# A change to a kernel

A Trainium2 kernel in Tile for eight cores. Each change is traced through the code before it is run; then its result is given, and at the end why.

## The inputs

From the reference program:

~~~python
D_MODEL = 1024
BATCH = 1
SEQ = 1024
DEPTH = 1
CHUNK = 64
Q_BLOCK = 128
N_HEADS_ATTN = 8
HEAD_DIM = 64
V_HEAD_DIM = 2 * HEAD_DIM
QK_WIDTH = N_HEADS_ATTN * 2 * HEAD_DIM
ATTN_WIDTH = N_HEADS_ATTN * V_HEAD_DIM
POOL_WINDOWS = (2, 4, 8, 16)
N_POOL_GROUPS = len(POOL_WINDOWS)
POOL_WIDTH = D_MODEL
POOL_GROUP_WIDTH = POOL_WIDTH // N_POOL_GROUPS
N_BRANCHES = 2
IN_WIDTH = 2 * QK_WIDTH + ATTN_WIDTH + POOL_WIDTH + N_BRANCHES * D_MODEL
D_FF = 4 * D_MODEL
NUM_BUCKETS = 32
MAX_DISTANCE = 128
NORM_EPS = 1e-6
SUBLN_EPS = 1e-5
NEG_INF = -1e30
kernel_name = "chunk_causal_diffattn_pool_gated_hybrid"
_drawn_inputs = setup_float32
def setup_float32(seed: int = 0) -> dict:
    key = jax.random.key(0)
    ks = jax.random.split(key, 20)
    f32 = jnp.float32
    nrm = lambda k, shape, s: jax.random.normal(k, shape, f32) * s
    return {
        "x": nrm(ks[0], (BATCH, SEQ, D_MODEL), 1.0),
        "ln_mix_g": 1.0 + nrm(ks[1], (DEPTH, D_MODEL), 0.02),
        "w_in": nrm(ks[2], (DEPTH, D_MODEL, IN_WIDTH), D_MODEL ** -0.5),
        "rel_bias_table": nrm(ks[3], (NUM_BUCKETS, N_HEADS_ATTN), 0.5),
        "lambda_q1": nrm(ks[4], (DEPTH, HEAD_DIM), 0.1),
        "lambda_k1": nrm(ks[5], (DEPTH, HEAD_DIM), 0.1),
        "lambda_q2": nrm(ks[6], (DEPTH, HEAD_DIM), 0.1),
        "lambda_k2": nrm(ks[7], (DEPTH, HEAD_DIM), 0.1),
        "subln_g": 1.0 + nrm(ks[8], (DEPTH, V_HEAD_DIM), 0.02),
        "w_proj_attn": nrm(ks[9], (DEPTH, ATTN_WIDTH, D_MODEL), ATTN_WIDTH ** -0.5),
        "w_pool_grp": nrm(ks[10], (DEPTH, N_POOL_GROUPS, POOL_GROUP_WIDTH, POOL_GROUP_WIDTH), POOL_GROUP_WIDTH ** -0.5),
        "pool_scale": 1.0 + nrm(ks[11], (DEPTH, POOL_WIDTH), 0.02),
        "w_proj_pool": nrm(ks[12], (DEPTH, POOL_WIDTH, D_MODEL), POOL_WIDTH ** -0.5),
        "w_out": nrm(ks[13], (DEPTH, D_MODEL, D_MODEL), D_MODEL ** -0.5),
        "ln_mlp_g": 1.0 + nrm(ks[14], (DEPTH, D_MODEL), 0.02),
        "w_mlp_up": nrm(ks[15], (DEPTH, D_MODEL, D_FF), D_MODEL ** -0.5),
        "w_mlp_down": nrm(ks[16], (DEPTH, D_FF, D_MODEL), D_FF ** -0.5),
        "ln_final_g": 1.0 + nrm(ks[17], (D_MODEL,), 0.02),
    }
def setup_float32(seed=0):
    import zlib
    import numpy as np
    out = dict(_drawn_inputs(seed))
    spreads = {}
    factors = {'ln_mix_g': 2.938,
     'lambda_k1': 4.504,
     'lambda_q2': 4.8,
     'subln_g': 53.491,
     'pool_scale': 17.472,
     'ln_mlp_g': 10.74,
     'ln_final_g': 8.198}
    for name, (base, spread) in spreads.items():
        noise = np.random.default_rng([zlib.crc32(name.encode()), seed]).standard_normal(out[name].shape)
        drawn = base * np.exp(spread * noise) if base else spread * noise
        out[name] = __import__('jax').numpy.asarray(drawn.astype(out[name].dtype))
    for name, factor in factors.items():
        out[name] = (out[name] * factor).astype(out[name].dtype)
    return out
def setup_inputs():
    return {k: jnp.asarray(v).astype(jnp.bfloat16) for k, v in setup_float32(0).items()}
~~~

## The kernel

This version passes the check below.

~~~python
import math
import numpy as np
import ml_dtypes
from concourse import mybir, bass
from concourse.libnrt import PhysicalAddress, get_dma_mask_from_physical, logical_to_physical_core_id
from concourse.kernels.custom_comms.operand import DstId, remote_transfer
BF = mybir.dt.bfloat16
F32 = mybir.dt.float32
ALU = mybir.AluOpType
ACTF = mybir.ActivationFunctionType
AX = mybir.AxisListType
GR = [list(range(8))]
P = 128
EPS = 1e-6
SUB_EPS = 1e-5
LAM_INIT = 0.8 - 0.6 * math.exp(-0.3 * 0)
def input_shard_spec():
    c = ("core_a", "core_b", "hbm")
    return {"rel_bias_table": (None, c)}
def _bucket(rel):
    nb, max_exact = 16, 8
    out = []
    for r in rel:
        n = abs(int(r))
        b = nb if r > 0 else 0
        if n < max_exact:
            out.append(b + n)
        else:
            v = np.log(np.float32(n) / np.float32(max_exact)) / np.float32(math.log(128 / max_exact)) * np.float32(nb - max_exact)
            out.append(b + min(max_exact + int(np.float32(v)), nb - 1))
    return out
def _onehot():
    rel = [n - 255 for n in range(384)]
    m = np.zeros((32, 384), np.float32)
    for n, b in enumerate(_bucket(rel)):
        m[b, n] += 1.0
        m[15, n] -= 1.0
    return m
def _band():
    t = np.zeros((8, 128, 4, 128), np.float32)
    tp, tt = np.meshgrid(np.arange(128), np.arange(128), indexing="ij")
    eye = np.eye(128, dtype=np.float32)
    for c in range(8):
        w = (2, 4, 8, 16)[c // 2]
        inside = (tt - tp >= 0) & (tt - tp < w)
        t[c, :, 0] = inside / w - eye
        t[c, :, 1] = (tt + 128 - tp < w) / w
        first = inside / np.minimum(tt + 1, w) - eye
        hi = first.astype(ml_dtypes.bfloat16).astype(np.float32)
        t[c, :, 2] = hi
        t[c, :, 3] = first - hi
    return t.reshape(8 * 128, 512).astype(ml_dtypes.bfloat16)
def _cores(arm):
    lg = arm.logical
    me = lg % 8
    node4 = arm.node_id_4 & 1
    phys = [logical_to_physical_core_id(lg - me + r, node4, trn_type="TRN2") for r in range(8)]
    return me, phys
def _a2a(tc, cc, sem, src, dst, ranks=range(8), wait=True):
    for arm in tc.SwitchCoreId([mybir.EngineType.Pool], n=256):
        me, phys = _cores(arm)
        masks = {r: get_dma_mask_from_physical(phys[me], phys[r]) for r in ranks}
        taken, tr = 0, []
        for r in sorted(ranks, key=lambda r: bin(masks[r]).count("1")):
            free = masks[r] & ~taken
            eng = [e for e in range(16) if free >> e & 1][:2]
            m = sum(1 << e for e in eng)
            taken |= m
            pa = PhysicalAddress.from_phys(phys[r])
            tr.append(remote_transfer(dst_ids=[DstId(rid=pa.rid, pnc=pa.pnc)], dma_engine_mask=m,
                                      remote_sem=cc.sems[sem].sem, src=src(r), dst=dst[:, me, :]))
        cc.remote_dma_fused(tr, local_sem=cc.sems[-1])
    if wait:
        cc.wait_inc(cc.sems[sem], 16, acquire=[dst[:]])
def _send0(tc, cc, src, dst):
    for arm in tc.SwitchCoreId([mybir.EngineType.Pool], n=256):
        me, phys = _cores(arm)
        m = get_dma_mask_from_physical(phys[me], phys[0])
        eng = [e for e in range(16) if m >> e & 1][:8]
        pa = PhysicalAddress.from_phys(phys[0])
        cc.remote_dma_fused([remote_transfer(dst_ids=[DstId(rid=pa.rid, pnc=pa.pnc)],
                                             dma_engine_mask=sum(1 << e for e in eng),
                                             remote_sem=cc.sems[me].sem, src=src, dst=dst(me))],
                            local_sem=cc.sems[-1])
def _recv0(tc, cc, waits):
    for arm in tc.SwitchCoreId([mybir.EngineType.Pool], n=256):
        me, _ = _cores(arm)
        if me == 0:
            for r, tiles in waits:
                cc.wait_inc(cc.sems[r], 40, acquire=tiles)
def kernel(tc, ins, outs):
    nc = tc.nc
    out = outs[0]
    V, S, G, T, SP = nc.vector, nc.scalar, nc.gpsimd, nc.tensor, nc.sync
    ident_d = nc.inline_tensor(np.eye(128).astype(ml_dtypes.bfloat16), name="c_ident")
    flip_d = nc.inline_tensor(np.ascontiguousarray(np.eye(128)[::-1]).astype(ml_dtypes.bfloat16), name="c_flip")
    oh_d = nc.inline_tensor(_onehot().astype(ml_dtypes.bfloat16), name="c_onehot")
    band_d = nc.inline_tensor(_band(), name="c_band")
    x_d = ins["x"][0]
    win_d = ins["w_in"][0].rearrange("(k p) (s c) -> p k s c", p=P, s=6)
    with tc.sbuf_pool(name="keep", bufs=1) as kp, \
         tc.sbuf_pool(name="wts", bufs=13) as wp, \
         tc.sbuf_pool(name="work", bufs=2) as wk, \
         tc.sbuf_pool(name="small", bufs=4) as sp4, \
         tc.psum_pool(name="ps", bufs=2) as pp, \
         nc.allow_non_contiguous_dma(reason="small strided loads"), \
         nc.allow_low_precision(reason="bf16 operands"), \
         tc.manual_schedule():
        early = tc.sbuf_pool(name="early", bufs=1, side="right")
        ep = early.__enter__()
        xt = [ep.tile([P, 1024], BF, name=f"x{i}") for i in range(8)]
        win = [ep.tile([P, 8, P], BF, name=f"win{s}") for s in range(4)]
        wg = ep.tile([P, 8, 256], BF, name="wg")
        ident = kp.tile([P, P], BF, name="ident")
        flip = kp.tile([P, P], BF, name="flip")
        tmp = [wk.tile([P, 8, P], BF, name="aT") for _ in range(2)]
        rows = tmp[0][0:24, 0, :]
        gfr = tmp[1][0:1, :, :].rearrange("o k p -> o (k p)")
        gall = kp.tile([P, 24], BF, name="gall")
        gallf = kp.tile([P, 24], F32, name="gallf")
        g1, psc, gm = gall[:, 0:8], gall[:, 8:16], gall[:, 16:24]
        g1f, gmf = gallf[:, 0:8], gallf[:, 16:24]
        onesr = tmp[0][0:1, 1, :]
        V.memset(onesr, 1.0)
        tab = kp.tile([32, 1], BF, name="tab")
        oh = ep.tile([32, 384], BF, name="oh")
        for i in range(4):
            SP.dma_start(out=xt[i][:], in_=x_d[i * P:(i + 1) * P, :])
        G.dma_start(out=ident[:], in_=ident_d[:, :])
        G.dma_start(out=tab[:], in_=ins["rel_bias_table"][:, :])
        G.dma_start(out=oh[:], in_=oh_d[:, :])
        G.dma_start(out=flip[:], in_=flip_d[:, :])
        for j, n in enumerate(("ln_mix_g", "pool_scale", "ln_mlp_g")):
            SP.dma_start(out=rows[8 * j:8 * j + 8, :], in_=ins[n][0].rearrange("(k p) -> k p", p=P))
        SP.dma_start(out=gfr, in_=ins["ln_final_g"][:].rearrange("(o c) -> o c", o=1))
        pid = SP.partition_id()
        for s in range(3):
            SP.dma_start(out=win[s][:], in_=win_d[:, :, s, bass.ds(pid * P, P)])
        lamv = ep.tile([P, 4, 64], BF, name="lamv")
        for i, n in enumerate(("lambda_q1", "lambda_k1", "lambda_q2", "lambda_k2")):
            SP.dma_start(out=xt[i + 4][:], in_=x_d[(i + 4) * P:(i + 5) * P, :])
            SP.dma_start(out=lamv[:, i, :], in_=ins[n][0].partition_broadcast(P))
        SP.dma_start(out=win[3][:], in_=win_d[:, :, 3, bass.ds(pid * P, P)])
        warm = wk.tile([P, 1024], BF, name="at")
        V.memset(warm[:], 0.0)
        one = kp.tile([P, 1], F32, name="one")
        V.memset(one[:], 1.0)
        S.activation(out=one[:], in_=one[:], func=ACTF.Exp)
        def heat(n, cols=512):
            wps = pp.tile([P, 512], F32, name="mm")
            for _ in range(n):
                T.matmul(out=wps[:, :cols], lhsT=warm[:, 0:P], rhs=warm[:, :cols], start=True, stop=True)
        heat(12)
        bsb = kp.tile([1, 384], BF, name="bsb")
        hank = kp.tile([P, 256], BF, name="hank")
        bv = bsb[0:1, :]
        hsrc = bass.AP(tensor=bv.tensor, offset=bv.offset, ap=[[bv.ap[0][0], 1], [1, P], [1, 256]])
        def ld_hank():
            bps = pp.tile([P, 384], F32, name="mm")
            T.matmul(out=bps[0:1, :], lhsT=tab[:], rhs=oh[:], start=True, stop=True)
            S.copy(out=bsb[:], in_=bps[0:1, :])
            SP.dma_start(out=hank[:], in_=hsrc)
        mhalf = kp.tile([P, 2], F32, name="mhalf")
        V.memset(mhalf[:], -0.5)
        qz = ep.tile([P, 2, 1024], BF, name="qz")
        V.memset(qz[64:128, 0, :], 0.0)
        V.memset(qz[0:64, 1, :], 0.0)
        hT = ep.tile([P, 8, 1024], BF, name="hT")
        kT = ep.tile([P, 1024], BF, name="kT")
        vt = ep.tile([P, 8, P], BF, name="vt")
        ut = ep.tile([P, 8, P], BF, name="ut")
        ssq = kp.tile([P, 8, 2], F32, name="ssq")
        ms = kp.tile([P, 8], F32, name="ms")
        rs = kp.tile([P, 8], F32, name="rs")
        sqa = wk.tile([P, 1024], BF, name="p0")
        sqv = wk.tile([P, 1024], BF, name="p1")
        def stats(i):
            S.activation(out=sqa[:, 0:512], in_=xt[i][:, 0:512], func=ACTF.Square, scale=1.0 / 32, accum_out=ssq[:, i, 0:1])
            V.scalar_tensor_tensor(out=sqv[:, 0:512], in0=xt[i][:, 512:1024], scalar=1.0 / 1024, in1=xt[i][:, 512:1024], op0=ALU.mult, op1=ALU.mult, accum_out=ssq[:, i, 1:2])
        def rstd(i):
            V.scalar_tensor_tensor(out=ms[:, i:i + 1], in0=ssq[:, i, 0:1], scalar=EPS, in1=ssq[:, i, 1:2], op0=ALU.add, op1=ALU.add)
            G.tensor_tensor(out=rs[:, i:i + 1], in0=ms[:, i:i + 1], in1=mhalf[:, 0:1], op=ALU.pow)
        def scale_x(i):
            V.tensor_scalar(out=xt[i][:], in0=xt[i][:], scalar1=rs[:, i:i + 1], scalar2=None, op0=ALU.mult)
        def trans(i, act):
            tp = pp.tile([P, 8, P], BF, name="S" if i == 3 else "tp")
            for k in range(8):
                T.transpose(out=tp[:, k, :], in_=xt[i][:, k * P:(k + 1) * P], identity=ident[:])
            if act:
                S.copy(out=hT[:, :, i * P:(i + 1) * P], in_=tp[:])
            else:
                V.tensor_copy(out=hT[:, :, i * P:(i + 1) * P], in_=tp[:])
        def fold(eng, w, c, k0=0, k1=8):
            eng.tensor_tensor(out=w[:, k0:k1, :], in0=w[:, k0:k1, :], in1=g1[:, k0:k1].unsqueeze(2).to_broadcast([P, k1 - k0, c]), op=ALU.mult)
        def pj(w, n):
            ps = pp.tile([P, 512], F32, name="mm")
            for k in range(8):
                T.matmul(out=ps[:], lhsT=w[:, k, :], rhs=hT[:, k, n * 512:(n + 1) * 512], start=(k == 0), stop=(k == 7))
            return ps
        def pj_q(n):
            sl = slice(n * 512, (n + 1) * 512)
            ps = pp.tile([P, 512], F32, name="mm")
            for t0 in (0, 256):
                for k in range(8):
                    T.matmul(out=ps[:, t0:t0 + 256], lhsT=win[0][:, k, :], rhs=hT[:, k, t0:t0 + 256], start=(k == 0), stop=(k == 7))
            S.mul(out=qz[0:64, 0, sl], in_=ps[0:64, :], mul=0.125)
            S.mul(out=qz[64:128, 1, sl], in_=ps[64:128, :], mul=0.125)
        def pj_k(n):
            ps = pj(win[1], n)
            S.copy(out=kT[:, n * 512:(n + 1) * 512], in_=ps[:])
        def pj_tok(w, dst, n):
            ps = pp.tile([P, 4, P], F32, name="S")
            for b in range(4):
                t0 = (n * 4 + b) * P
                for k in range(8):
                    T.matmul(out=ps[:, b, :], lhsT=hT[:, k, t0:t0 + P], rhs=w[:, k, :], start=(k == 0), stop=(k == 7))
            S.copy(out=dst[:, n * 4:(n + 1) * 4, :], in_=ps[:])
        stats(0)
        rstd(0)
        stats(1)
        rstd(1)
        scale_x(0)
        stats(2)
        rstd(2)
        scale_x(1)
        stats(3)
        tpg = pp.tile([P, 24], BF, name="tp")
        T.transpose(out=tpg[:], in_=rows, identity=ident[0:24, 0:24])
        S.copy(out=gall[:], in_=tpg[:])
        S.copy(out=gallf[:], in_=tpg[:])
        trans(0, True)
        heat(1)
        rstd(3)
        scale_x(2)
        trans(1, True)
        scale_x(3)
        fold(G, win[0], P, 0, 4)
        for k in range(4, 8):
            S.mul(out=win[0][:, k, :], in_=win[0][:, k, :], mul=g1f[:, k:k + 1])
        gf = kp.tile([P, 1024], BF, name="gf")
        gps = pp.tile([P, 1024], F32, name="S")
        for h in range(2):
            T.matmul(out=gps[:, h * 512:(h + 1) * 512], lhsT=onesr, rhs=gfr[:, h * 512:(h + 1) * 512], start=True, stop=True)
        trans(2, False)
        trans(3, False)
        ld_hank()
        S.copy(out=gf[:], in_=gps[:])
        gsub = kp.tile([P, 1], BF, name="gsub")
        SP.dma_start(out=gsub[:], in_=ins["subln_g"][0].rearrange("(p o) -> p o", o=1))
        SP.dma_start(out=wg[:], in_=ins["w_in"][0].rearrange("(k p) c -> p k c", p=P)[:, :, bass.ds(pid * 256 + 4096, 256)])
        band = ep.tile([P, 4, P], BF, name="band")
        SP.dma_start(out=band[:], in_=band_d[bass.ds(pid * P, P), :].rearrange("p (a t) -> p a t", a=4))
        wgrp = kp.tile([P, 4, 2, 256], BF, name="wgrp")
        SP.dma_start(out=wgrp[:], in_=ins["w_pool_grp"][0].rearrange("g (h p) d -> p g h d", p=P))
        xo = kp.tile([P, 1024], BF, name="xo")
        SP.dma_start(out=xo[:], in_=x_d[bass.ds(7 * P - pid * P, P), :])
        def ld_cols(ap, j):
            return ap.rearrange("(k p) c -> p k c", p=P)[:, :, j * 512:(j + 1) * 512], [8, 512]
        def ld_rows(ap, j):
            return ap.rearrange("(k p) c -> p k c", p=P)[:, j * 4:(j + 1) * 4, :], [4, 1024]
        views = ([ld_cols(ins["w_proj_pool"][0], j) for j in range(2)] + [ld_cols(ins["w_proj_attn"][0], j) for j in range(2)]
                 + [ld_cols(ins["w_out"][0], j) for j in range(2)] + [ld_cols(ins["w_mlp_up"][0], j) for j in range(8)]
                 + [ld_rows(ins["w_mlp_down"][0], j) for j in range(8)])
        big = []
        issued = [0]
        def load(upto):
            first = issued[0]
            for j in range(first, int(2 * upto)):
                view, shape = views[j // 2]
                if j % 2 == 0:
                    big.append(wp.tile([P] + shape, BF, name="big"))
                t, k0, k1 = big[j // 2], (j % 2) * shape[0] // 2, (j % 2 + 1) * shape[0] // 2
                if first and j == first:
                    G.memset(t[:, k0, 0:2], 0.0)
                SP.dma_start(out=t[:, k0:k1, :], in_=view[:, k0:k1, :])
            issued[0] = int(2 * upto)
        load(6.5)
        fold(G, win[1], P, 0, 4)
        fold(V, win[1], P, 4, 8)
        fold(G, win[2], P)
        for i in (4, 5):
            stats(i)
            rstd(i)
        pj_q(0)
        scale_x(4)
        stats(6)
        scale_x(5)
        rstd(6)
        stats(7)
        rstd(7)
        lt = ep.tile([P, 64], F32, name="lt")
        ls = kp.tile([P, 2], F32, name="ls")
        for j in range(2):
            V.scalar_tensor_tensor(out=lt[:], in0=lamv[:, 2 * j, :], scalar=1.0, in1=lamv[:, 2 * j + 1, :], op0=ALU.mult, op1=ALU.mult, accum_out=ls[:, j:j + 1])
        V.memset(hank[64:128, 192:256], -1e30)
        pj_k(0)
        scale_x(6)
        scale_x(7)
        le = kp.tile([P, 2], F32, name="le")
        S.activation(out=le[:], in_=ls[:], func=ACTF.Exp)
        pj_tok(win[2], vt, 0)
        fold(G, win[3], P, 0, 4)
        trans(4, True)
        trans(5, False)
        fold(V, win[3], P, 4, 8)
        fold(G, wg, 256)
        nlam = kp.tile([P, 1], F32, name="nlam")
        V.scalar_tensor_tensor(out=nlam[:], in0=le[:, 1:2], scalar=-LAM_INIT, in1=le[:, 0:1], op0=ALU.add, op1=ALU.subtract)
        gsubf = kp.tile([P, 1], F32, name="gsubf")
        V.tensor_scalar(out=gsubf[:], in0=gsub[:], scalar1=1.0 - LAM_INIT, scalar2=None, op0=ALU.mult)
        srcz = kp.tile([P, 8, P], BF, name="srcz")
        dstz = kp.tile([P, 8, P], BF, name="dstz")
        srcg = [kp.tile([P, 8, P], BF, name=f"srcg{j}") for j in range(2)]
        dstg = [kp.tile([P, 8, P], BF, name=f"dstg{j}") for j in range(2)]
        oT = [kp.tile([P, P], BF, name=f"oT{r}") for r in range(8)]
        def half_T(w, n, evac):
            box = []
            def u0():
                box.append(pp.tile([P, 512], F32, name="mm"))
                for k in range(4):
                    T.matmul(out=box[0][:], lhsT=w[:, k, :], rhs=hT[:, k, n * 512:(n + 1) * 512], start=(k == 0), stop=False)
            def u1():
                for k in range(4, 8):
                    T.matmul(out=box[0][:], lhsT=w[:, k, :], rhs=hT[:, k, n * 512:(n + 1) * 512], start=False, stop=(k == 7))
                return lambda: evac(box[0], n)
            return [(True, u0), (False, u1)]
        def half_tok(w, dst, n):
            box = []
            def part(b0):
                for b in (b0, b0 + 1):
                    t0 = (n * 4 + b) * P
                    for k in range(8):
                        T.matmul(out=box[0][:, b, :], lhsT=hT[:, k, t0:t0 + P], rhs=w[:, k, :], start=(k == 0), stop=(k == 7))
            def u0():
                box.append(pp.tile([P, 4, P], F32, name="mm"))
                part(0)
            def u1():
                part(2)
                return lambda: S.copy(out=dst[:, n * 4:(n + 1) * 4, :], in_=box[0][:])
            return [(True, u0), (False, u1)]
        def ev_q(ps, n):
            sl = slice(n * 512, (n + 1) * 512)
            S.mul(out=qz[0:64, 0, sl], in_=ps[0:64, :], mul=0.125)
            S.mul(out=qz[64:128, 1, sl], in_=ps[64:128, :], mul=0.125)
        def ev_k(ps, n):
            S.copy(out=kT[:, n * 512:(n + 1) * 512], in_=ps[:])
        def ev_g(j):
            def ev(ps, n):
                S.activation(out=srcg[j][:, n * 4:(n + 1) * 4, :], in_=ps[:].rearrange("p (b t) -> p b t", t=P), func=ACTF.Tanh, scale=0.5)
            return ev
        def pj_z(n):
            def u():
                ps = pp.tile([P, 4, P], F32, name="mm")
                for b in range(4):
                    t = n * 4 + b
                    mats = [(t, 2), (t, 3)] if t == 0 else [(t, 0), (t - 1, 1)]
                    for e, (tb, m) in enumerate(mats):
                        T.matmul(out=ps[:, b, :], lhsT=ut[:, tb, :], rhs=band[:, m, :], start=(e == 0), stop=(e == 1))
                return lambda: S.copy(out=srcz[:, n * 4:(n + 1) * 4, :], in_=ps[:])
            return [(True, u)]
        zz = kp.tile([P, 8, P], BF, name="zz")
        def grp(h):
            def u():
                ps = pp.tile([P, 4, P], F32, name="mm")
                for q in range(4):
                    g, d = 2 * h + q // 2, q % 2
                    for e in range(2):
                        T.matmul(out=ps[:, q, :], lhsT=wgrp[:, g, e, d * P:(d + 1) * P], rhs=dstz[:, 2 * g + e, :], start=(e == 0), stop=(e == 1))
                return lambda: V.tensor_tensor(out=zz[:, 4 * h:4 * h + 4, :], in0=ps[:], in1=psc[:, 4 * h:4 * h + 4].unsqueeze(2).to_broadcast([P, 4, P]), op=ALU.mult)
            return [(True, u)]
        def gated(dst, h, ps, r0):
            for j in range(2):
                V.scalar_tensor_tensor(out=dst.rearrange("p (a j) t -> p a j t", j=2)[:, :, j, :], in0=dstg[j][:, r0 + 2 * h:r0 + 2 + 2 * h, :], scalar=1.0,
                                       in1=ps[:].rearrange("p (a j) t -> p a j t", j=2)[:, :, j, :], op0=ALU.add, op1=ALU.mult)
        pmx = {}
        def quarters_P(h):
            def u(b):
                if b == 0:
                    pmx[h] = pp.tile([P, 4, P], F32, name="S" if h else "mm")
                proj_half(big[h], zz, pmx[h], b, b + 1)
            return [lambda b=b: u(b) for b in range(4)]
        def proj_half(w, rhs, ps, b0=0, b1=4):
            for b in range(b0, b1):
                for k in range(8):
                    T.matmul(out=ps[:, b, :], lhsT=w[:, k, b * P:(b + 1) * P], rhs=rhs[:, k, :], start=(k == 0), stop=(k == 7))
        oR = kp.tile([P, 8, P], BF, name="oR")
        coll = tc.collective(replica_groups=GR, shared_outs=[dstz[:], dstg[0][:], dstg[1][:], oR[:]], sems=5)
        cc = coll.__enter__()
        st = {}
        def qk(i, c):
            L = (i + 1) * P
            if i not in st:
                st[i] = dict(nm=sp4.tile([P, 2], F32, name="nm"), l=sp4.tile([P, 2], F32, name="lsum"), p=[None, None], s=[None, None])
            sp = st[i]["s"][c] = pp.tile([P, 1024], F32, name="S")
            b0 = max(0, (i - 1) * P)
            for n0 in range(0, L, 512):
                n1 = min(n0 + 512, L)
                lo, hi = max(n0, b0), n1
                has_b = hi > lo
                T.matmul(out=sp[:, n0:n1], lhsT=qz[:, c, i * P:(i + 1) * P], rhs=kT[:, n0:n1], start=True, stop=not has_b)
                if has_b:
                    h0 = lo - (i - 1) * P
                    T.matmul(out=sp[:, lo:hi], lhsT=flip[:], rhs=hank[:, h0:h0 + hi - lo], start=False, stop=True)
        def mx(i, c):
            s = st[i]
            V.tensor_reduce(out=s["nm"][:, c:c + 1], in_=s["s"][c][:, :(i + 1) * P], op=ALU.max, axis=AX.X, negate=True)
        def ex(i, c):
            s, L = st[i], (i + 1) * P
            s["p"][c] = pt = wk.tile([P, 1024], BF, name=f"p{c}")
            S.activation(out=pt[:, :L], in_=s["s"][c][:, :L], func=ACTF.Exp, bias=s["nm"][:, c:c + 1], accum_out=s["l"][:, c:c + 1])
        def combine(i):
            s, L = st[i], (i + 1) * P
            r1 = sp4.tile([P, 1], F32, name="r1")
            V.reciprocal(out=r1[:], in_=s["l"][:, 1:2])
            sc = sp4.tile([P, 1], F32, name="sc")
            V.scalar_tensor_tensor(out=sc[:], in0=r1[:], scalar=nlam[:], in1=s["l"][:, 0:1], op0=ALU.mult, op1=ALU.mult)
            s["a"] = at = wk.tile([P, 1024], BF, name="at")
            V.scalar_tensor_tensor(out=at[:, :L], in0=s["p"][1][:, :L], scalar=sc[:], in1=s["p"][0][:, :L], op0=ALU.mult, op1=ALU.add)
        def turn(i):
            s = st[i]
            tp = pp.tile([P, 8, P], BF, name="tp")
            for j in range(i + 1):
                T.transpose(out=tp[:, j, :], in_=s["a"][:, j * P:(j + 1) * P], identity=ident[:])
            s["tp"] = tp
        def ev_aT(i):
            s = st[i]
            s["aT"] = aT = wk.tile([P, 8, P], BF, name="aT")
            S.copy(out=aT[:, :i + 1, :], in_=s["tp"][:, :i + 1, :])
        def pv(i):
            s = st[i]
            op = pp.tile([P, P], F32, name="tp")
            for j in range(i + 1):
                T.matmul(out=op[:], lhsT=s["aT"][:, j, :], rhs=vt[:, j, :], start=(j == 0), stop=(j == i))
            s["op"] = op
        def osq(i):
            s = st[i]
            s["oss"] = oss = sp4.tile([P, 1], F32, name="oss")
            oj = wk.tile([P, P], BF, name="oj")
            S.activation(out=oj[:], in_=s["op"][:], func=ACTF.Square, accum_out=oss[:])
        def onrm(*blocks):
            w = len(blocks)
            om = sp4.tile([P, w], F32, name="om")
            for a, i in enumerate(blocks):
                s = st[i]
                e2 = sp4.tile([P, 1], F32, name="e2")
                V.tensor_scalar(out=e2[:], in0=s["l"][:, 0:1], scalar1=s["l"][:, 0:1], scalar2=SUB_EPS, op0=ALU.mult, op1=ALU.mult)
                V.scalar_tensor_tensor(out=om[:, a:a + 1], in0=s["oss"][:], scalar=1.0 / P, in1=e2[:], op0=ALU.mult, op1=ALU.add)
            orr = sp4.tile([P, w], F32, name="orr")
            G.tensor_tensor(out=orr[:], in0=om[:], in1=mhalf[:, 0:w], op=ALU.pow)
            for a, i in enumerate(blocks):
                st[i]["orr"] = orr[:, a:a + 1]
        def onorm(i):
            s = st[i]
            s["on"] = on = sp4.tile([P, P], BF, name="on")
            V.tensor_scalar(out=on[:], in0=s["op"][:], scalar1=s["orr"], scalar2=None, op0=ALU.mult)
        def oturn(i, tag="tp"):
            s = st[i]
            tp2 = pp.tile([P, P], BF, name=tag)
            T.transpose(out=tp2[:], in_=s["on"][:], identity=ident[:])
            s["tp2"] = tp2
        def ev_oT(i):
            S.mul(out=oT[i][:], in_=st[i]["tp2"][:], mul=gsubf[:])
        units = (half_T(win[0], 1, ev_q) + half_T(win[1], 1, ev_k) + pj_z(0) + half_tok(win[3], ut, 1) + half_tok(win[2], vt, 1)
                 + pj_z(1) + half_T(wg[:, :, 0:P], 0, ev_g(0)) + half_T(wg[:, :, 0:P], 1, ev_g(0))
                 + half_T(wg[:, :, P:2 * P], 0, ev_g(1)) + grp(1) + half_T(wg[:, :, P:2 * P], 1, ev_g(1)))
        units.insert(15, grp(0)[0])
        units2 = quarters_P(0) + quarters_P(1)
        def fill2(n):
            for _ in range(n):
                units2.pop(0)()
        pend = []
        def flush(n=0):
            while len(pend) > n:
                pend.pop(0)()
        def fill(n):
            for _ in range(n):
                opens, u = units.pop(0)
                if opens:
                    flush(1)
                e = u()
                if e:
                    pend.append(e)
        order = (1, 2, 3, 7, 6, 5, 4, 0)
        qk(1, 0)
        qk(1, 1)
        mx(1, 0)
        mx(1, 1)
        ex(1, 0)
        ex(1, 1)
        trans(6, True)
        trans(7, False)
        uu = half_tok(win[3], ut, 0)
        uu[0][1]()
        qk(2, 0)
        mx(2, 0)
        pend.append(uu[1][1]())
        ex(2, 0)
        zsrc = lambda r: srcz[:, 7 - r, :]
        for pos, i in enumerate(order[:6]):
            n, n2 = order[pos + 1], order[pos + 2]
            prev = order[pos - 1] if pos > 0 else None
            prev2 = order[pos - 2] if pos > 1 else None
            qk(n, 1)
            if prev2 is not None:
                ev_oT(prev2)
            if i != 5:
                flush()
            if prev is not None:
                pv(prev)
                osq(prev)
            if i == 5:
                fill(1)
            qk(n2, 0)
            combine(i)
            if i == 5:
                _a2a(tc, cc, 1, lambda r: srcg[0][:, 7 - r, :], dstg[0])
                load(9.5)
            if i == 5:
                flush(1)
            if prev is not None:
                onrm(prev)
            mx(n, 1)
            if i == 5:
                flush()
                _a2a(tc, cc, 2, lambda r: srcg[1][:, 7 - r, :], dstg[1], range(4, 8), False)
                load(10)
            if i == 7:
                fill(1)
            turn(i)
            ev_aT(i)
            if i == 6:
                fill(1)
                flush()
            ex(n, 1)
            if prev is not None:
                onorm(prev)
            if i == 7:
                _a2a(tc, cc, 0, zsrc, dstz)
                load(8.5)
            mx(n2, 0)
            ex(n2, 0)
            fill({1: 4, 2: 3, 3: 3, 7: 2, 6: 2, 5: 2}[i])
            if prev is not None:
                oturn(prev)
            flush(0 if i == 5 else 1)
        qk(0, 1)
        ev_oT(6)
        pv(5)
        osq(5)
        _a2a(tc, cc, 3, lambda r: oT[7 - r][:], oR, (6, 5, 4, 1, 0), False)
        combine(4)
        fill(1)
        assert not units
        mx(0, 1)
        onrm(5)
        turn(4)
        ex(0, 1)
        flush()
        ev_aT(4)
        _a2a(tc, cc, 2, lambda r: srcg[1][:, 7 - r, :], dstg[1], range(4))
        load(10.5)
        combine(0)
        onorm(5)
        fill2(2)
        turn(0)
        ev_aT(0)
        pv(4)
        oturn(5, "S")
        pv(0)
        osq(4)
        osq(0)
        ev_oT(5)
        _a2a(tc, cc, 3, lambda r: oT[7 - r][:], oR, (2,), False)
        onrm(4, 0)
        fill2(4)
        onorm(4)
        onorm(0)
        oturn(4, "S")
        ev_oT(4)
        fill2(1)
        oturn(0, "S")
        ev_oT(0)
        fill2(1)
        early.__exit__(None, None, None)
        lpool = tc.sbuf_pool(name="late", bufs=1, side="right", reuse_waits="tile")
        lp = lpool.__enter__()
        m1 = lp.tile([P, 8, P], F32, name="m1")
        _a2a(tc, cc, 3, lambda r: oT[7 - r][:], oR, (3, 7))
        load(22)
        cc.wait_inc(cc.sems[-1], 64, acquire_for_writing=[srcz[:], srcg[0][:], srcg[1][:]] + [t[:] for t in oT], block_collective=True)
        coll.__exit__(None, None, None)
        gated(m1[:, 0:4, :], 0, pmx[0], 4)
        gated(m1[:, 4:8, :], 1, pmx[1], 4)
        m2 = lp.tile([P, 8, P], F32, name="m2")
        mT = lp.tile([P, 8, P], BF, name="mT")
        for h in range(2):
            hs = slice(4 * h, 4 * h + 4)
            ps = pp.tile([P, 4, P], F32, name="mm")
            proj_half(big[2 + h], oR, ps)
            gated(m2[:, hs, :], h, ps, 0)
            V.tensor_tensor(out=mT[:, hs, :], in0=m2[:, hs, :], in1=m1[:, hs, :], op=ALU.add)
        x2 = lp.tile([P, 1024], F32, name="x2")
        x2b = lp.tile([P, 1024], BF, name="x2b")
        ss2 = kp.tile([P, 2], F32, name="ss2")
        h2T = lp.tile([P, 8, P], BF, name="h2T")
        sj = lp.tile([P, 1024], BF, name="sj")
        xp = [pp.tile([P, 256], F32, name="S"), pp.tile([P, 256], F32, name="S"), pp.tile([P, 512], F32, name="mm")]
        xc = [(0, 256), (256, 512), (512, 1024)]
        def wout(q, k0, k1):
            c0, c1 = xc[q]
            for k in range(k0, k1):
                T.matmul(out=xp[q][:], lhsT=mT[:, k, :], rhs=big[4 + c0 // 512][:, k, c0 % 512:c0 % 512 + c1 - c0], start=(k == 0), stop=(k == 7))
        def resid(dst, q, c0, c1):
            o = xc[q][0]
            V.scalar_tensor_tensor(out=dst[:, c0:c1], in0=xp[q][:, c0 - o:c1 - o], scalar=0.5, in1=xo[:, c0:c1], op0=ALU.mult, op1=ALU.add)
        tx = {}
        def x2turn(k0):
            tx[k0] = tp = pp.tile([P, 2, P], BF, name="tp")
            for k in range(2):
                T.transpose(out=tp[:, k, :], in_=x2b[:, (k0 + k) * P:(k0 + k + 1) * P], identity=ident[:])
        def ev_h2(k0, act):
            if act:
                for k in range(2):
                    S.mul(out=h2T[:, k0 + k, :], in_=tx[k0][:, k, :], mul=gmf[:, k0 + k:k0 + k + 1])
            else:
                V.tensor_tensor(out=h2T[:, k0:k0 + 2, :], in0=tx[k0][:], in1=gm[:, k0:k0 + 2].unsqueeze(2).to_broadcast([P, 2, P]), op=ALU.mult)
        for q in range(3):
            wout(q, 0, 4)
        wout(0, 4, 8)
        resid(x2b, 0, 0, 256)
        wout(1, 4, 8)
        resid(x2b, 1, 256, 512)
        wout(2, 4, 5)
        x2turn(0)
        ev_h2(0, True)
        wout(2, 5, 7)
        x2turn(2)
        ev_h2(2, True)
        wout(2, 7, 8)
        resid(x2b, 2, 512, 768)
        resid(x2b, 2, 768, 1024)
        actT = lp.tile([P, 32, P], BF, name="actT")
        def up(f, ps, k0, k1):
            for k in range(k0, k1):
                for b in range(4):
                    T.matmul(out=ps[:, b, :], lhsT=big[6 + f][:, k, b * P:(b + 1) * P], rhs=h2T[:, k, :], start=(k == 0 and b == 0), stop=(k == 7), skip_group_check=True)
        def act(f, ps):
            rl = wk.tile([P, 4, P], F32, name="p0")
            S.activation(out=rl[:], in_=ps[:], func=ACTF.Relu)
            V.tensor_tensor(out=actT[:, f * 4:f * 4 + 4, :], in0=rl[:], in1=rl[:], op=ALU.mult)
        up0 = pp.tile([P, 4, P], F32, name="mm")
        up(0, up0, 0, 2)
        up(0, up0, 2, 3)
        x2turn(4)
        ev_h2(4, False)
        up(0, up0, 3, 4)
        x2turn(6)
        ev_h2(6, True)
        resid(x2, 2, 512, 1024)
        resid(x2, 0, 0, 256)
        resid(x2, 1, 256, 512)
        up(0, up0, 4, 8)
        act(0, up0)
        for f in range(1, 8):
            ps = pp.tile([P, 4, P], F32, name="mm")
            up(f, ps, 0, 8)
            act(f, ps)
            if f == 1:
                for h in range(2):
                    hs = slice(h * 512, (h + 1) * 512)
                    S.activation(out=sj[:, hs], in_=x2[:, hs], func=ACTF.Square, accum_out=ss2[:, h:h + 1])
                sm = kp.tile([P, 1], F32, name="sm")
                V.tensor_tensor(out=sm[:], in0=ss2[:, 0:1], in1=ss2[:, 1:2], op=ALU.add)
                sm2 = kp.tile([P, 1], F32, name="sm2")
                V.tensor_scalar(out=sm2[:], in0=sm[:], scalar1=1.0 / 1024, scalar2=EPS, op0=ALU.mult, op1=ALU.add)
                r2 = kp.tile([P, 1], F32, name="r2")
                V.reciprocal(out=r2[:], in_=sm2[:])
        fin = [lp.tile([P, 1024], BF, name=f"fin{r}") for r in range(8)]
        rr = [lp.tile([P, 1], F32, name=f"rr{r}") for r in range(8)]
        for t in fin + rr:
            G.memset(t[:], 0.0)
        warm1 = kp.tile([P, 1], F32, name="warm1")
        S.activation(out=warm1[:], in_=one[:], func=ACTF.Sqrt)
        yd = [pp.tile([P, 512], F32, name="S") for _ in range(2)]
        yl = [pp.tile([P, P], F32, name="mm") for _ in range(2)]
        pieces = [(yd[0][:], 0, 512), (yd[1][:, 0:256], 512, 768), (yl[0][:], 768, 896), (yl[1][:], 896, 1024)]
        def down(fb, p):
            acc, c0, c1 = pieces[p]
            T.matmul(out=acc, lhsT=actT[:, fb, :], rhs=big[14 + fb // 4][:, fb % 4, c0:c1], start=(fb == 0), stop=(fb == 31))
        for ps, fbs in (((0, 1), range(4)), ((2, 3), range(4)), ((0, 1, 2, 3), range(4, 22))):
            for fb in fbs:
                for p in ps:
                    down(fb, p)
        for p in range(4):
            for fb in range(22, 32):
                down(fb, p)
        x3 = lp.tile([P, 1024], F32, name="x3")
        x3g = lp.tile([P, 1024], BF, name="x3g")
        own = lp.tile([P, 1024], BF, name="own")
        ss3 = kp.tile([P, 5], F32, name="ss3")
        G.memset(ss3[:, 4:5], EPS)
        sm4 = kp.tile([P, 1], F32, name="sm4")
        r3 = kp.tile([P, 1], F32, name="r3")
        with tc.collective(replica_groups=GR, shared_outs=[t[:] for t in fin + rr], sems=9) as cc:
            def x3_piece(p):
                acc, c0, c1 = pieces[p]
                V.scalar_tensor_tensor(out=x3[:, c0:c1], in0=acc, scalar=r2[:], in1=x2[:, c0:c1], op0=ALU.mult, op1=ALU.add)
                S.activation(out=sj[:, c0:c1], in_=x3[:, c0:c1], func=ACTF.Square, scale=1.0 / 32, accum_out=ss3[:, p:p + 1])
            def send_piece(p):
                _, c0, c1 = pieces[p]
                V.tensor_tensor(out=x3g[:, c0:c1], in0=x3[:, c0:c1], in1=gf[:, c0:c1], op=ALU.mult)
                _send0(tc, cc, x3g[:, c0:c1], lambda me: fin[me][:, c0:c1])
            for p in range(2):
                x3_piece(p)
                send_piece(p)
            x3_piece(2)
            x3_piece(3)
            send_piece(2)
            send_piece(3)
            V.tensor_reduce(out=sm4[:], in_=ss3[:], op=ALU.add, axis=AX.X)
            V.reciprocal(out=sm4[:], in_=sm4[:])
            S.activation(out=r3[:], in_=sm4[:], func=ACTF.Sqrt)
            _send0(tc, cc, r3[:], lambda me: rr[me][:])
            for c0 in (0, 512):
                V.tensor_scalar(out=own[:, c0:c0 + 512], in0=x3g[:, c0:c0 + 512], scalar1=r3[:], scalar2=None, op0=ALU.mult)
            _recv0(tc, cc, [(r, [fin[r][:], rr[r][:]]) for r in range(8)])
            cc.wait_inc(cc.sems[-1], 40, acquire_for_writing=[x3g[:, 0:512], x3g[:, 512:768], x3g[:, 768:896], x3g[:, 896:1024], r3[:]], block_collective=True)
        for r in (1, 4, 5, 6, 2, 3, 7):
            for c0, c1 in ((0, 512), (512, 1024)) if r == 1 else ((0, 1024),):
                V.tensor_scalar(out=fin[r][:, c0:c1], in0=fin[r][:, c0:c1], scalar1=rr[r][:], scalar2=None, op0=ALU.mult)
        for arm in tc.SwitchCoreId([mybir.EngineType.SP], n=256):
            if _cores(arm)[0] == 0:
                for r in (0, 1, 4, 5, 6, 2, 3, 7):
                    t = fin[r] if r else own
                    for c0, c1 in ((0, 512), (512, 1024)) if r < 2 else ((0, 1024),):
                        SP.dma_start(out=out[0][(7 - r) * P:(8 - r) * P, c0:c1], in_=t[:, c0:c1])
        lpool.__exit__(None, None, None)
~~~

## The check

Each version is built for the chip and then run in the instruction-level simulator with its race detector on. The run must end, and the outputs must be finite and agree with the reference within bounds. A version can fail by a data race, a semaphore race, a deadlock, NaN or inf, wrong values, a read of memory that it has not written, or a refusal by the build. The simulator fills memory that was never written with NaN and refuses most reads of bytes that still belong to an earlier tile. Tile gives a tile its slot at its first write; tiles of one tag take their slots in the order in which the code first writes them, while other ready work may be reordered; a deadlock over slots is found when the kernel is built. The race detector takes semaphore waits and drains, with what follows from them, as order. Queue order serves between TensorE's matmuls and transposes, except in the row-tile case below; on another engine it does not order a compute instruction's write after an earlier compute instruction's read, whatever the distance. It also counts as data races, when nothing orders them, two engines on one PSUM bank and 32-partition quadrant, reads included; two matmuls from different row tiles of one tiling mode into one bank and quadrant; and two Pool instructions in which different Q7 cores both read or both write the same 16 partitions, the cores being counted from each operand's start partition. A wait on an engine's compute instruction covers its earlier compute instructions. Most reads of SBUF or PSUM bytes last written under another tensor's name are refused, padding included.

## Change 1, to the kernel above

~~~diff
--- before.py
+++ after.py
@@ -72,6 +72,18 @@
         cc.remote_dma_fused(tr, local_sem=cc.sems[-1])
     if wait:
         cc.wait_inc(cc.sems[sem], 16, acquire=[dst[:]])
+def _share4(tc, cc, src, dst):
+    for arm in tc.SwitchCoreId([mybir.EngineType.Pool], n=256):
+        me, phys = _cores(arm)
+        tr = []
+        for j in range(4):
+            r = me // 4 * 4 + j
+            m = 15 << 4 * ((me + j) % 4)
+            assert m & ~get_dma_mask_from_physical(phys[me], phys[r]) == 0
+            pa = PhysicalAddress.from_phys(phys[r])
+            tr.append(remote_transfer(dst_ids=[DstId(rid=pa.rid, pnc=pa.pnc)], dma_engine_mask=m,
+                                      remote_sem=cc.sems[5].sem, src=src, dst=dst[:, 3 - me % 4, :, :]))
+        cc.remote_dma_fused(tr, local_sem=cc.sems[-1])
 def _send0(tc, cc, src, dst):
     for arm in tc.SwitchCoreId([mybir.EngineType.Pool], n=256):
         me, phys = _cores(arm)
@@ -108,7 +120,7 @@
          tc.manual_schedule():
         early = tc.sbuf_pool(name="early", bufs=1, side="right")
         ep = early.__enter__()
-        xt = [ep.tile([P, 1024], BF, name=f"x{i}") for i in range(8)]
+        xt = [ep.tile([P, 1024], BF, name=f"x{i}") for i in range(5)]
         win = [ep.tile([P, 8, P], BF, name=f"win{s}") for s in range(4)]
         wg = ep.tile([P, 8, 256], BF, name="wg")
         ident = kp.tile([P, P], BF, name="ident")
@@ -134,11 +146,12 @@
             SP.dma_start(out=rows[8 * j:8 * j + 8, :], in_=ins[n][0].rearrange("(k p) -> k p", p=P))
         SP.dma_start(out=gfr, in_=ins["ln_final_g"][:].rearrange("(o c) -> o c", o=1))
         pid = SP.partition_id()
-        for s in range(3):
+        for s in range(2):
             SP.dma_start(out=win[s][:], in_=win_d[:, :, s, bass.ds(pid * P, P)])
+        SP.dma_start(out=xt[4][:], in_=x_d[bass.ds(7 * P - (pid % 4) * P, P), :])
+        SP.dma_start(out=win[2][:], in_=win_d[:, :, 2, bass.ds(pid * P, P)])
         lamv = ep.tile([P, 4, 64], BF, name="lamv")
         for i, n in enumerate(("lambda_q1", "lambda_k1", "lambda_q2", "lambda_k2")):
-            SP.dma_start(out=xt[i + 4][:], in_=x_d[(i + 4) * P:(i + 5) * P, :])
             SP.dma_start(out=lamv[:, i, :], in_=ins[n][0].partition_broadcast(P))
         SP.dma_start(out=win[3][:], in_=win_d[:, :, 3, bass.ds(pid * P, P)])
         warm = wk.tile([P, 1024], BF, name="at")
@@ -165,8 +178,13 @@
         qz = ep.tile([P, 2, 1024], BF, name="qz")
         V.memset(qz[64:128, 0, :], 0.0)
         V.memset(qz[0:64, 1, :], 0.0)
-        hT = ep.tile([P, 8, 1024], BF, name="hT")
+        hT = ep.tile([P, 8, 512], BF, name="hT")
+        hX = ep.tile([P, 8, P], BF, name="hX")
+        hR = ep.tile([P, 4, 8, P], BF, name="hR")
         kT = ep.tile([P, 1024], BF, name="kT")
+        dstz = kp.tile([P, 8, P], BF, name="dstz")
+        dstg = [kp.tile([P, 8, P], BF, name=f"dstg{j}") for j in range(2)]
+        oR = kp.tile([P, 8, P], BF, name="oR")
         vt = ep.tile([P, 8, P], BF, name="vt")
         ut = ep.tile([P, 8, P], BF, name="ut")
         ssq = kp.tile([P, 8, 2], F32, name="ssq")
@@ -186,16 +204,23 @@
             tp = pp.tile([P, 8, P], BF, name="S" if i == 3 else "tp")
             for k in range(8):
                 T.transpose(out=tp[:, k, :], in_=xt[i][:, k * P:(k + 1) * P], identity=ident[:])
-            if act:
+            if i == 4:
+                V.tensor_copy(out=hX[:, 0:5, :], in_=tp[:, 0:5, :])
+                S.copy(out=hX[:, 5:8, :], in_=tp[:, 5:8, :])
+            elif act:
                 S.copy(out=hT[:, :, i * P:(i + 1) * P], in_=tp[:])
             else:
                 V.tensor_copy(out=hT[:, :, i * P:(i + 1) * P], in_=tp[:])
         def fold(eng, w, c, k0=0, k1=8):
             eng.tensor_tensor(out=w[:, k0:k1, :], in0=w[:, k0:k1, :], in1=g1[:, k0:k1].unsqueeze(2).to_broadcast([P, k1 - k0, c]), op=ALU.mult)
+        def hs(k, n):
+            return hR[:, :, k, :] if n else hT[:, k, :]
+        def ht(k, t):
+            return hR[:, t - 4, k, :] if t > 3 else hT[:, k, t * P:(t + 1) * P]
         def pj(w, n):
             ps = pp.tile([P, 512], F32, name="mm")
             for k in range(8):
-                T.matmul(out=ps[:], lhsT=w[:, k, :], rhs=hT[:, k, n * 512:(n + 1) * 512], start=(k == 0), stop=(k == 7))
+                T.matmul(out=ps[:], lhsT=w[:, k, :], rhs=hs(k, n), start=(k == 0), stop=(k == 7))
             return ps
         def pj_q(n):
             sl = slice(n * 512, (n + 1) * 512)
@@ -205,15 +230,11 @@
                     T.matmul(out=ps[:, t0:t0 + 256], lhsT=win[0][:, k, :], rhs=hT[:, k, t0:t0 + 256], start=(k == 0), stop=(k == 7))
             S.mul(out=qz[0:64, 0, sl], in_=ps[0:64, :], mul=0.125)
             S.mul(out=qz[64:128, 1, sl], in_=ps[64:128, :], mul=0.125)
-        def pj_k(n):
-            ps = pj(win[1], n)
-            S.copy(out=kT[:, n * 512:(n + 1) * 512], in_=ps[:])
         def pj_tok(w, dst, n):
             ps = pp.tile([P, 4, P], F32, name="S")
             for b in range(4):
-                t0 = (n * 4 + b) * P
                 for k in range(8):
-                    T.matmul(out=ps[:, b, :], lhsT=hT[:, k, t0:t0 + P], rhs=w[:, k, :], start=(k == 0), stop=(k == 7))
+                    T.matmul(out=ps[:, b, :], lhsT=ht(k, n * 4 + b), rhs=w[:, k, :], start=(k == 0), stop=(k == 7))
             S.copy(out=dst[:, n * 4:(n + 1) * 4, :], in_=ps[:])
         stats(0)
         rstd(0)
@@ -277,60 +298,59 @@
         load(6.5)
         fold(G, win[1], P, 0, 4)
         fold(V, win[1], P, 4, 8)
-        fold(G, win[2], P)
-        for i in (4, 5):
-            stats(i)
-            rstd(i)
+        stats(4)
+        rstd(4)
+        fold(G, win[2], P, 0, 4)
         pj_q(0)
         scale_x(4)
-        stats(6)
-        scale_x(5)
-        rstd(6)
-        stats(7)
-        rstd(7)
+        fold(V, win[2], P, 4, 8)
         lt = ep.tile([P, 64], F32, name="lt")
         ls = kp.tile([P, 2], F32, name="ls")
         for j in range(2):
             V.scalar_tensor_tensor(out=lt[:], in0=lamv[:, 2 * j, :], scalar=1.0, in1=lamv[:, 2 * j + 1, :], op0=ALU.mult, op1=ALU.mult, accum_out=ls[:, j:j + 1])
         V.memset(hank[64:128, 192:256], -1e30)
-        pj_k(0)
-        scale_x(6)
-        scale_x(7)
         le = kp.tile([P, 2], F32, name="le")
+        coll = tc.collective(replica_groups=GR, shared_outs=[hR[:], dstz[:], dstg[0][:], dstg[1][:], oR[:]], sems=6)
+        cc = coll.__enter__()
+        kps = pp.tile([P, 512], F32, name="mm")
+        for k in range(8):
+            if k == 4:
+                trans(4, True)
+            T.matmul(out=kps[:], lhsT=win[1][:, k, :], rhs=hs(k, 0), start=(k == 0), stop=(k == 7))
+        _share4(tc, cc, hX[:], hR)
+        S.copy(out=kT[:, 0:512], in_=kps[:])
         S.activation(out=le[:], in_=ls[:], func=ACTF.Exp)
+        fold(G, win[3], P, 0, 4)
         pj_tok(win[2], vt, 0)
-        fold(G, win[3], P, 0, 4)
-        trans(4, True)
-        trans(5, False)
         fold(V, win[3], P, 4, 8)
-        fold(G, wg, 256)
+        fold(G, wg, 256, 0, 2)
+        cc.wait_inc(cc.sems[5], 16, acquire=[hR[:]])
+        fold(G, wg, 256, 2, 8)
         nlam = kp.tile([P, 1], F32, name="nlam")
         V.scalar_tensor_tensor(out=nlam[:], in0=le[:, 1:2], scalar=-LAM_INIT, in1=le[:, 0:1], op0=ALU.add, op1=ALU.subtract)
         gsubf = kp.tile([P, 1], F32, name="gsubf")
         V.tensor_scalar(out=gsubf[:], in0=gsub[:], scalar1=1.0 - LAM_INIT, scalar2=None, op0=ALU.mult)
         srcz = kp.tile([P, 8, P], BF, name="srcz")
-        dstz = kp.tile([P, 8, P], BF, name="dstz")
         srcg = [kp.tile([P, 8, P], BF, name=f"srcg{j}") for j in range(2)]
-        dstg = [kp.tile([P, 8, P], BF, name=f"dstg{j}") for j in range(2)]
         oT = [kp.tile([P, P], BF, name=f"oT{r}") for r in range(8)]
         def half_T(w, n, evac):
             box = []
             def u0():
                 box.append(pp.tile([P, 512], F32, name="mm"))
+                box.append(box[0][:].rearrange("p (b t) -> p b t", t=P) if n else box[0][:])
                 for k in range(4):
-                    T.matmul(out=box[0][:], lhsT=w[:, k, :], rhs=hT[:, k, n * 512:(n + 1) * 512], start=(k == 0), stop=False)
+                    T.matmul(out=box[1], lhsT=w[:, k, :], rhs=hs(k, n), start=(k == 0), stop=False)
             def u1():
                 for k in range(4, 8):
-                    T.matmul(out=box[0][:], lhsT=w[:, k, :], rhs=hT[:, k, n * 512:(n + 1) * 512], start=False, stop=(k == 7))
+                    T.matmul(out=box[1], lhsT=w[:, k, :], rhs=hs(k, n), start=False, stop=(k == 7))
                 return lambda: evac(box[0], n)
             return [(True, u0), (False, u1)]
         def half_tok(w, dst, n):
             box = []
             def part(b0):
                 for b in (b0, b0 + 1):
-                    t0 = (n * 4 + b) * P
                     for k in range(8):
-                        T.matmul(out=box[0][:, b, :], lhsT=hT[:, k, t0:t0 + P], rhs=w[:, k, :], start=(k == 0), stop=(k == 7))
+                        T.matmul(out=box[0][:, b, :], lhsT=ht(k, n * 4 + b), rhs=w[:, k, :], start=(k == 0), stop=(k == 7))
             def u0():
                 box.append(pp.tile([P, 4, P], F32, name="mm"))
                 part(0)
@@ -383,9 +403,6 @@
             for b in range(b0, b1):
                 for k in range(8):
                     T.matmul(out=ps[:, b, :], lhsT=w[:, k, b * P:(b + 1) * P], rhs=rhs[:, k, :], start=(k == 0), stop=(k == 7))
-        oR = kp.tile([P, 8, P], BF, name="oR")
-        coll = tc.collective(replica_groups=GR, shared_outs=[dstz[:], dstg[0][:], dstg[1][:], oR[:]], sems=5)
-        cc = coll.__enter__()
         st = {}
         def qk(i, c):
             L = (i + 1) * P
@@ -487,8 +504,6 @@
         mx(1, 1)
         ex(1, 0)
         ex(1, 1)
-        trans(6, True)
-        trans(7, False)
         uu = half_tok(win[3], ut, 0)
         uu[0][1]()
         qk(2, 0)
@@ -587,7 +602,7 @@
         m1 = lp.tile([P, 8, P], F32, name="m1")
         _a2a(tc, cc, 3, lambda r: oT[7 - r][:], oR, (3, 7))
         load(22)
-        cc.wait_inc(cc.sems[-1], 64, acquire_for_writing=[srcz[:], srcg[0][:], srcg[1][:]] + [t[:] for t in oT], block_collective=True)
+        cc.wait_inc(cc.sems[-1], 80, acquire_for_writing=[hX[:], srcz[:], srcg[0][:], srcg[1][:]] + [t[:] for t in oT], block_collective=True)
         coll.__exit__(None, None, None)
         gated(m1[:, 0:4, :], 0, pmx[0], 4)
         gated(m1[:, 4:8, :], 1, pmx[1], 4)
~~~

### Trace

1. The diff in order.
   - `_share4`: a new Pool transfer, four destinations per core, four DMA engines each, `remote_sem=cc.sems[5]`, `local_sem=cc.sems[-1]`, source `hX`, destination `hR[:, 3 - me % 4]`.
   - `xt`: eight tiles become five. `xt[4]` holds row block 7 - pid%4. The loads of blocks 5 to 7 go.
   - `hT` shrinks to [P,8,512]. `hX` [P,8,P] and `hR` [P,4,8,P] are added to `early`. `dstz`, `dstg` and `oR` move earlier.
   - `trans(4)` evacuates into `hX` with two engines. `hs`/`ht` choose `hT` or `hR`. `pj_k` goes.
   - stats/rstd/scale for 5 to 7 go, and the folds of `win[2]` and `wg` are split.
   - The collective opens early with `sems=6` and five shared outputs. The K matmuls are inlined around `trans(4)`, then come `_share4` and `cc.wait_inc(cc.sems[5], 16, acquire=[hR[:]])`.
   - `half_T`, `half_tok` and `pj_tok` read through `hs`/`ht`. `trans(6)` and `trans(7)` go. The final local wait rises from 64 to 80 with `hX` added.

2. Does each slot of `hR` receive the right token block? Core 0 loads block 7 and writes slot 3. Core 2 loads block 5 and writes slot 1. Core 7 has pid%4 = 3, loads block 4 and writes slot 0. `ht(k, t)` reads slot t-4, so t = 7 gives slot 3 and t = 4 gives slot 0. The group base `me // 4 * 4` gives cores 0-3 and 4-7, each holding all four blocks, with j covering the core itself. The mapping is closed by `dst[:, 3 - me % 4, :, :]`.

3. Engine masks. For me = 1: j = 0 gives (1)%4, so engines 4-7; j = 1 gives 8-11; j = 2 gives 12-15; j = 3 gives 0-3. The four are disjoint. Whether routing permits them is tested by the `assert`; the body of `get_dma_mask_from_physical` is left out, so that cannot be decided here.

4. Increment counts. In the kernel before the change `_a2a` uses two engines per destination, and a receiver of eight senders waits for 16, so one engine posts one increment. In `_share4` a receiver has four senders with four engines each, which is 16. Locally, the old total is (8+4+8+5+4+1+2) = 32 transfers times 2 = 64. The new call adds 4 times 4 = 16, which gives 80. Each constant agrees with its own stream taken alone.

5. Are the two streams on different semaphores? With `sems=5` the old code used indices 0, 1, 2, 3 and `cc.sems[-1]`, which is exactly five names, the last being index 4. The closing collective has `sems=9`, uses `cc.sems[me]` for 0 to 7 and `cc.sems[-1]`, exactly nine. So the list length fits the argument in both. With `sems=6` the indices are 0 to 5, and `cc.sems[-1]` is `cc.sems[5]`. Index 4 is used by nobody. `remote_sem=cc.sems[5].sem` and `local_sem=cc.sems[-1]` therefore name one semaphore.

6. Run the wait with numbers. On core 0, `_share4` yields up to 16 local completion increments on semaphore 5, and the peers' and its own arrivals yield another 16 on the same one. `cc.wait_inc(cc.sems[5], 16, acquire=[hR[:]])` can be met by 16 local increments and no arrival from cores 1, 2 or 3, or by 8 and 8, or by 16 arrivals. The Trainium skill's page on DMA warns of this: when two DMAs in flight share one semaphore, one's early completions fill the other's count, and data still reads stale. Here slots 0 to 2 of `hR` on core 0 could be read by `hs(k, 1)` before they land. That is a wait that different increments can meet.

7. Does something else order it? Between `_share4` and the wait, Pool does `fold(G, win[3], P, 0, 4)` and `fold(G, wg, 256, 0, 2)`, neither of which awaits a peer. The other engines' work is local as well. Nothing in the printed lines ties the local completions to the peers' arrivals.

8. Does it hang? All posts on semaphore 5 come to 16 + 80 = 96, and the waits ask for 16 and 80. If the waits consume in turn they sum to 96; if they are absolute, 80 is reached. No wait is starved. The final wait is loosened likewise if counted absolutely, since 16 remote arrivals can stand in for 16 local ones. The fault is therefore ambiguity rather than a hang.

9. PSUM in the new code. `trans(4, True)` sits inside the accumulation into `kps`. Its tile has tag `tp`, another bank than tag `mm`, so the transpose's flag clearing does not reach the open K group. The tile is 8*128*2 = 2048 bytes, one bank, read by VectorE (0:5) and ScalarE (5:8). Would that collide? The reads are on one tensor and one bank, and Tile serializes same-bank accesses of two engines within a tensor. Closed.

10. Operands. `half_T` with n = 1 has output `p (b t) -> p b t` and moving operand `hR[:, :, k, :]`, [P,4,128] with step 1024 along the partition, 512 columns. Dim 0 alone carries partitions. n = 0 stays flat at 512 columns. `pj` is left without a caller.

11. Names. `hs` is a function and later `hs = slice(...)` in the same `kernel` scope. All units that call the function run before `assert not units`, and the slice appears only after the collective closes. Closed by that position.

12. Writers before reads. `hX` gets 0:5 from VectorE and 5:8 from ScalarE, all eight planes, before `_share4`. `hR` has only remote writers. `xt[4]` passes stats(4), rstd(4) and scale_x(4) before `trans(4)`. `win[2]` is folded 0:4 on Pool and 4:8 on VectorE before `pj_tok`.

13. `hX` is named in the late `acquire_for_writing` after `early.__exit__`. The first write to the late pool, `m1` in `gated`, follows that wait. How the builder treats a tile named after its pool closes is not printed, so no verdict rests on it. Space falls: `early` loses 6 KiB of `xt` and 8 KiB of `hT` and gains 2 + 8 KiB.

14. Weighing. The aliasing of steps 5 and 6 follows from printed indices and holds on every schedule, because both increment streams target the waited semaphore. The stale read of `hR` is its consequence and depends on timing. The mask assertion and the late mention of `hX` are unsettled but show no fault. The forecast is a semaphore race at the wait on `cc.sems[5]`.

Verdict before the run: it fails with a semaphore race (chance of passing: 6 in 100).

### Result

The version failed with a semaphore race.

~~~text
concourse.bass_interp.WorkerRaceCondition: Worker process crashed during simulation: 1 (exit code 1), 5 (exit code 1), 6 (exit code 1), 8 (exit code 1)
Worker 1 raised bass_rust.SemaphoreRace: PE (I-6176) waits for semaphore $106 collective_5_88 >= 16, which can be met by core 0 (I-368) (incremented it to 4), Pool (I-368) (incremented it to 20) and also by Pool (I-368) (incremented it to 20): on hardware the wait may pass after either.
(The other workers' errors are in this exception's `raised`, and on stderr.)
~~~

## Trying a fix

Step 5 found it: with `sems=6`, `cc.sems[-1]` is `cc.sems[5]`. The PE wait on `collective_5_88` >= 16 guards `hR`; core 0's arrival (to 4) and Pool's I-368 (to 20) both feed it. Arrivals need their own semaphore; unused index 4 supplies it without enlarging the collective.

~~~diff
--- before.py
+++ after.py
@@ -83,5 +83,5 @@
             pa = PhysicalAddress.from_phys(phys[r])
             tr.append(remote_transfer(dst_ids=[DstId(rid=pa.rid, pnc=pa.pnc)], dma_engine_mask=m,
-                                      remote_sem=cc.sems[5].sem, src=src, dst=dst[:, 3 - me % 4, :, :]))
+                                      remote_sem=cc.sems[4].sem, src=src, dst=dst[:, 3 - me % 4, :, :]))
         cc.remote_dma_fused(tr, local_sem=cc.sems[-1])
 def _send0(tc, cc, src, dst):
@@ -325,5 +325,5 @@
         fold(V, win[3], P, 4, 8)
         fold(G, wg, 256, 0, 2)
-        cc.wait_inc(cc.sems[5], 16, acquire=[hR[:]])
+        cc.wait_inc(cc.sems[4], 16, acquire=[hR[:]])
         fold(G, wg, 256, 2, 8)
         nlam = kp.tile([P, 1], F32, name="nlam")
~~~

Index 4 now receives only four senders' four increments, so 16 requires every arrival in `hR`. Local completions alone make up the 80 on `cc.sems[-1]`. The space total and semaphore count stay the same. The remaining risk is a hidden fault in reuse of `hX` or `hR` bytes after `early` closes; the Pool wait precedes the Pool memsets of `fin`, which probably cover `hX`, so a pass is likely. Chance of passing: 84 in 100.

The patched version passed the check.

The run confirms that `_share4` and its wait on index 4 pass with the rest of change 1 in place; the patched version was not run on a chip. The patch cures the fault: nothing but arrivals can now release `hR`. It gives up no part of the change. Raising `sems` to 7 would also have parted the two streams, at the price of one more semaphore. That the `fin` memsets cover `hX` was a guess at the left-out allocator, and the pass does not prove it.

## Why change 1 failed

The deciding rule comes from the race detector: a wait must not be one that different increments can meet. For increments of transfers such as these, one left uncounted is safe only when it is ordered after the wait or after the increments that the wait counted, and nothing orders this core's own completions against its peers' arrivals. Before the change, arrivals used indices 0 to 3, and the last of five semaphores was left to local completions.

On a chip the same could do harm: 4 + 16 = 20 releases the read with 12 arrival increments outstanding, and the Trainium skill's DMA page records stale reads on trn2 when in-flight DMAs share a semaphore. This failing version on a chip is not run.

The trace in hindsight. The forecast was right. Step 5 decided it, and step 6 gave the consequence; both hold.

Step 7 finds rightly that nothing orders the two streams. The waiter in the message is PE, since `cc.wait_inc` there executes nothing on Pool and holds the later reads of `hR`.

The counts of steps 4 and 8 hold as well. The doubts left open in steps 3 and 13, the mask `assert` and `hX` in the late acquire, stay in the patched version, and the check accepted both; they rested on left-out builder code.

To carry over. When a transfer or a semaphore is added to a collective, work out which index `cc.sems[-1]` now is, and check that no arrivals share it with local completions unless something orders the two.
